# A change to a kernel

A Trainium2 kernel in raw Bass. Each change is traced through the code before it is run; then its result is given, and at the end why.

## The inputs

From the reference program:

~~~python
D_MODEL = 1024
BATCH = 1
SEQ = 256
DEPTH = 2
HEAD_DIM = 64
N_HEADS = D_MODEL // HEAD_DIM
D_MIX = N_HEADS * HEAD_DIM
H_A = N_HEADS // 2
H_B = N_HEADS - H_A
H_C = N_HEADS // 2
H_D = N_HEADS - H_C
D_FF = 256 * ((8 * D_MODEL + 3 * 256 - 1) // (3 * 256))
FFN_RES_WEIGHT = 0.5
Q_BLOCK = 128
MOBA_BLOCK = 256
MOBA_TOPK = 3
MOBA_Q_BLOCK = 64
DILATED_BRANCHES = ((128, 1), (512, 4), (2048, 16))
ROPE_THETA = 10000.0
RMS_EPS = 1e-6
N_EVEN = (DEPTH + 1) // 2
N_ODD = DEPTH // 2
DEPTH_2 = 1
NORM_EPS = 1e-6
PLE_DIM = 256
RW_HEADS = 8
RW_HEAD_DIM = 64
RW_WIDTH = RW_HEADS * RW_HEAD_DIM
RW_DECAY_LORA = 64
RW_ICLR_LORA = 64
RW_GATE_LORA = 128
RW_GN_EPS = 64e-5
RW_COLS = 3 * RW_WIDTH + 2 * RW_DECAY_LORA + 2 * RW_ICLR_LORA + RW_GATE_LORA
MLA_HEADS = 8
MLA_NOPE_DIM = 64
MLA_ROPE_DIM = 32
MLA_V_DIM = 64
MLA_QK_DIM = MLA_NOPE_DIM + MLA_ROPE_DIM
MLA_Q_RANK = 256
MLA_KV_RANK = 128
MLA_COLS = MLA_Q_RANK + MLA_KV_RANK + MLA_ROPE_DIM
N_BRANCHES = 2
def setup_inputs(seed=0):
    out = dict(first_inputs(seed))
    for name, value in second_inputs(seed + 1).items():
        if name != "x":
            out[name + "_2"] = value
    return out
def setup_inputs(seed=0):
    import zlib
    import numpy as np
    out = dict(_drawn_inputs(seed))
    spreads = {}
    factors = {'norm_ffn1': 2.891,
     'g_q_b': 7.936,
     'g_k_b': 8.0,
     'b_f': 3.716,
     'g_q_c': 6.557,
     'g_k_c': 6.888,
     'g_q_d': 8.0,
     'g_k_d': 8.0,
     'norm_ffn2': 3.442,
     'rw_w2_2': 64.0,
     'rw_a0_2': 3.967,
     'rw_k_k_2': 28.072,
     'rw_k_a_2': 8.646,
     'rw_gn_w_2': 26.584,
     'rw_gn_b_2': 64.0,
     'mla_g_qa_2': 8.0,
     'mla_g_kva_2': 5.497,
     'g_ple_2': 63.96,
     'rw_r_k_2': 5.367,
     'g_ffn_2': 8.0,
     'peer_u_2': 2.873}
    for name, (base, spread) in spreads.items():
        noise = np.random.default_rng([zlib.crc32(name.encode()), seed]).standard_normal(out[name].shape)
        drawn = base * np.exp(spread * noise) if base else spread * noise
        out[name] = __import__('jax').numpy.asarray(drawn.astype(out[name].dtype))
    for name, factor in factors.items():
        out[name] = (out[name] * factor).astype(out[name].dtype)
    return out
~~~

## The kernel

This version passes the check below. Parts that the changes do not touch are left out, as marked.

~~~python
from contextlib import ExitStack
import concourse.bass as bass
import numpy as np
from concourse import mybir
F32 = mybir.dt.float32
U32 = mybir.dt.uint32
F32R = mybir.dt.float32r
I32 = mybir.dt.int32
ACT = mybir.ActivationFunctionType
ALU = mybir.AluOpType
AX = mybir.AxisListType
P = 128
T = 256
D = 1024
KC = D // P
HD = 64
# ... lines 17 to 24 left out
VEC = {}
# ... lines 26 to 32 left out
    VEC[_name] = _n
    _n += _w
NVEC = _n
CON = {}
# ... lines 37 to 44 stand in the diff
NCON = _n
NFIRST = CON["ident"]
def constants():
    c = np.zeros((P, NCON), np.float32)
    def put(name, value):
        value = np.asarray(value, np.float32)
        c[: value.shape[0], CON[name] : CON[name] + value.shape[1]] = value
# ... lines 52 to 64 left out
    inv = (1.0 / (np.float32(10000.0) ** (np.arange(0, HD, 2, dtype=np.float32) / np.float32(HD)))).astype(np.float32)
    ang = (np.arange(T, dtype=np.float32)[:, None] * inv[None, :]).astype(np.float32).astype(np.float64)
    put("cos", np.tile(np.cos(ang).T, (4, 1)))
    put("sin", np.tile(np.sin(ang).T, (4, 1)))
    turn = np.zeros((P, P))
    for h in (0, HD):
        for j in range(32):
# ... lines 72 to 82 stand in the diff
    for l in range(6):
# ... lines 84 to 86 left out
        level[:, 1, l] = same & (row64 // n > col64 // n)
    put("level", level.reshape(P, -1))
# ... lines 89 to 96 stand in the diff
    return c
def pack_vectors(inputs):
    v = np.zeros((P, NVEC), np.float32)
    for name, at in VEC.items():
# ... lines 101 to 108 left out
def build(nc, A, out):
    ctx = ExitStack()
    with ctx:
        sb = lambda name, shape, dt=F32: ctx.enter_context(nc.sbuf_tensor(name + "_sb", shape, dt))
        sem = lambda name: ctx.enter_context(nc.semaphore(name))
        xT = sb("xT", [P, KC, T])
        xn_at = nc.sbuf_base
        xn = sb("xn", [P, KC, T])
        sq_at = nc.sbuf_base
        sq = sb("sq", [P, KC, T])
        RING = 6
        ring = sb("ring", [P, RING, 2048])
        con = sb("con", [P, NCON])
        vec = sb("vec", [P, NVEC])
        rstd = sb("rstd", [P, T])
        std = sb("std", [P, T])
# ... lines 125 to 130 left out
        bank = [ctx.enter_context(nc.psum_tensor(f"bank{b}", [P, 512], F32)) for b in range(8)]
        def view(at, *shape, dt=None):
            n = int(np.prod(shape))
            assert at + n <= ARENA
            v = arena[:, at : at + n]
            if dt is not None:
                v = v.bitcast(dt)
            names = "abcde"[: len(shape)]
            if len(shape) == 1:
                return v
            return v.rearrange(f"p ({' '.join(names)}) -> p {' '.join(names)}", **{n_: s for n_, s in zip(names[1:], shape[1:])})
        C = lambda name, w, off=0: con[:, CON[name] + off : CON[name] + off + w]
# ... lines 143 to 156 left out
        def S(name):
            if name not in named:
                named[name] = sem(name)
            return named[name]
# ... lines 161 to 201 left out
        def plan(label, b):
            fills[b] += 1
            assert label not in fill_of, label
            fill_of[label] = (b, fills[b])
        def fill_begin(pe, label):
            b, n = fill_of[label]
            if n > 1:
                pe.wait_ge(free[b], n - 1)
            return bank[b]
        def fill_end(ins, label):
            ins.then_inc(full[fill_of[label][0]], 1)
        def take(eng, label):
            b, n = fill_of[label]
            eng.wait_ge(full[b], n)
            return bank[b]
        def give(ins, label):
            ins.then_inc(free[fill_of[label][0]], 1)
# ... lines 219 to 221 left out
        def emptied(eng, label):
            b, n = fill_of[label]
            eng.wait_ge(free[b], n)
# ... lines 225 to 227 left out
            def link(self, eng, ins):
                ins.then_inc(self.s, 1)
                self.n += 1
                eng.wait_ge(self.s, self.n)
        at = {}
# ... lines 233 to 260 left out
        slot = lambda k, *shape: ring[:, k % RING, 0 : int(np.prod(shape))].rearrange("p (k n) -> p k n", k=shape[0])
# ... lines 262 to 269 left out
        rows = lambda w: w.rearrange("(k p) n -> p k n", p=P)
# ... lines 271 to 273 left out
        MIX = view(24064, KC, T)
        SQX = {n: view(0 if n in (1, 4) else 22016, KC, T) for n in range(6)}
# ... lines 276 to 279 left out
        MIXT = [view(12064 + 256 * j, 256) for j in range(2)]
# ... lines 281 to 298 left out
        QK_STEPS = (4, 6, 12, 14, 0, 2, 8, 10)
# ... lines 300 to 358 left out
        YM = view(7936, 4, T)
        YR = view(8960, 4, T)
# ... lines 361 to 364 left out
        KR = view(14624, T)
        CQN = view(14880, 2, T)
        CKVN = view(15392, T)
# ... lines 368 to 381 stand in the diff
        BT = view(14080, 8, 2, P)
# ... lines 383 to 444 left out
        HTOK = [spare[:, 2 * D : 3 * D], view(D, D)]
# ... lines 446 to 451 stand in the diff
        ask_of = lambda h, tb: (h, tb if h < EARLY_HEADS else BOTH)
# ... lines 453 to 464 stand in the diff
        SQT = view(6144, 8, P)
        GATE = view(3072, 8, P)
        QUAD = [slice(0, 4), slice(4, 8)]
        tokens_of = lambda tb: slice(tb * P, (tb + 1) * P)
        tail_step = lambda n, tb: 2 * tb + n - 8
# ... lines 470 to 487 left out
        for h in range(8):
            plan(("mq", h), h % 4)
# ... lines 490 to 497 stand in the diff
            for d in range(2):
# ... lines 499 to 555 left out
        for tb in range(2):
# ... lines 557 to 569 left out
        for tb in range(2):
# ... lines 571 to 584 left out
        def _(sp):
            def fetch(k, dst, src, i=0, wait=True):
                if wait and k >= RING:
                    who, n = freed(k - RING)
                    sp.wait_ge(who, n + RING * i)
                sp.dma_start(dst, src).then_inc(slot_loaded[k % RING], 16)
            def ffn(f):
                gate, up, down = ffn_w[f]
                def part(kind, g, i=0):
                    k = at["ffn", f] + place(kind, g)
                    n0 = i * 512 + g * 256
# ... lines 596 to 617 left out
            for l, w_in in ((0, A["w_in_ab"][0]), (1, A["w_in_cd"][0])):
                ffn(2 * l)
                for s in range(QKV_SLOTS):
                    n0 = 2 * D + 256 * s if s < 4 else QK_STEPS[s - 4] * P
                    fetch(at["qkv", l] + s, slot(at["qkv", l] + s, KC, 256), rows(w_in)[:, :, n0 : n0 + 256])
# ... lines 623 to 636 stand in the diff
# ... lines 637 to 660 left out
        def _(pe):
            owed = [0]
            owed_pairs = [0]
            def mm(dst, lhsT, rhs, start, stop_, loose=False):
                return pe.matmul(dst, lhsT, rhs, start=start, stop=stop_, skip_group_check=loose)
            def mm3(dst, w_hi, w_lo, x_hi, x_lo, start, stop_, loose=False):
                first = mm(dst, w_hi, x_hi, start, False, loose)
                mm(dst, w_lo, x_hi, False, False, loose)
                return first, mm(dst, w_hi, x_lo, False, stop_, loose)
            def release(ins):
                assert not (owed[0] and owed_pairs[0])
                for n, who in ((owed, slot_free), (owed_pairs, pair_used)):
                    if n[0]:
                        ins.then_inc(who, n[0])
                        n[0] = 0
            def have(k, i=0):
                pe.wait_ge(slot_loaded[k % RING], 16 * (k // RING + 1) + 16 * i)
            def norm(n):
                dst = fill_begin(pe, ("ssq", n))
# ... lines 680 to 744 left out
            OUT_EARLY = {0: ((0,), (4, 1), (5, 2)), 1: ((4, 5), (6, 7), (0, 1)), 2: ()}
# ... lines 746 to 802 left out
            def soft_scores(l, i):
# ... lines 804 to 806 left out
                for a, w, qb in WHOLE if l == 2 else BLOCKS:
# ... lines 808 to 813 stand in the diff
                        h, r = 2 * pair + e, slice(64 * e, 64 * e + 2)
                        ins = mm(b[e][:, a : a + w], FL[r, h, qb * P : (qb + 1) * P], FR[r, h, 0:w], False, True)
# ... lines 816 to 851 left out
            def soft_mixed(l, i):
                b = fill_begin(pe, ("mt", l, i))
                emptied(pe, ("ov", l, i))
                src = (MIXM if l == 2 else MIXT)[i % 2]
# ... lines 856 to 983 left out
# ... lines 984 to 994 stand in the diff
                    owed[0] += 1
                def chunks(i):
                    pe.wait_ge(split_ready, SPLIT0["in2", 0] + i + 1)
                    w = [part.rearrange("p (k n) -> p k n", k=KC) for part in (in2_hi(i), in2_lo(i))]
                    for half in range(2):
                        m = 2 * IN2_ORDER[i] + half
                        cols = slice(half * P, (half + 1) * P)
                        b = fill_begin(pe, ("u", m))
                        for kk in range(KC):
                            if i + half == 0:
                                pe.wait_ge(S("x2_ready"), kk + 1)
                            first, ins = mm3(b[:, 0:T], w[0][:, kk, cols], w[1][:, kk, cols], x2h[:, kk, :], xl[:, kk, :],
                                             kk == 0, kk == KC - 1)
                            if kk == 0:
                                release(first)
                        fill_end(ins, ("u", m))
                    owed_pairs[0] += 1
                rope_key()
                for i in range(3):
                    chunks(i)
# ... lines 1015 to 1023 stand in the diff
# ... lines 1024 to 1039 left out
            def latent_squares():
# ... lines 1041 to 1043 left out
                fill_end(mm(b[:, 0:T], C("ones", P), TMPM[:, 1, :], False, True), ("mssq", 0))
                b = fill_begin(pe, ("mssq", 1))
# ... lines 1046 to 1058 stand in the diff
                owed[0] += 1
                have(kq + 1)
# ... lines 1061 to 1081 stand in the diff
                pe.wait_ge(S("shifted"), 1)
# ... lines 1083 to 1109 left out
            def values():
                wkv = slot(at["mla"] + 1, 1, 1024)
# ... lines 1112 to 1121 left out
            def branch_part(branch, m):
                src = YM if branch else YR
# ... lines 1124 to 1285 left out
            def norm_block(tb):
                b = fill_begin(pe, ("ssq7", tb))
                for k in range(KC):
                    if k % 4 == 0:
                        pe.wait_ge(S("squares7"), 2 * tb + k // 4 + 1)
                    ins = mm(b[:, 0:P], C("ones", P), SQ7[tb][:, k, :], k == 0, k == KC - 1)
                    if k == 0:
                        release(ins)
                fill_end(ins, ("ssq7", tb))
            def experts():
                def scores(h, part):
                    b = fill_begin(pe, ("sc", h, part))
                    for c in range(2):
                        emptied(pe, ("pq", h, part, c))
                    for tb in blocks_of(part):
                        for c in range(2):
                            at_ = (2 * tb + c) * P
                            ins = mm(b[:, at_ : at_ + P], QP[:, qp_of(h, part, c), tokens_of(tb)], KEYS[:, 2 * h + c, :], True, True)
                    fill_end(ins, ("sc", h, part))
                def query(h, part, c):
# ... lines 1306 to 1309 left out
                    for kk in range(KC):
# ... lines 1311 to 1313 left out
                        if kk == 0:
                            release(ins)
# ... lines 1316 to 1325 stand in the diff
                        for k in range(4):
                            ins = pe.transpose(b[:, k * P : (k + 1) * P], xn[:, 4 * i + k, tokens_of(tb)], ident)
# ... lines 1328 to 1343 left out
                def weighted_rows(u):
                    tb, h = UNITS[u]
                    for e in range(16):
                        n = 16 * u + e
                        pe.wait_ge(S("diag_ready"), n + 1)
                        for half in range(2):
                            b = bank[2 * tb + half]
                            ins = mm(b[:, :], DG[n % ND], ROW[n % NR][:, D + 512 * half : D + 512 * half + 512],
                                     h + e == 0, h == 7 and e == 15)
# ... lines 1353 to 1364 stand in the diff
                                projection(m)
# ... lines 1366 to 1372 left out
                def square_sums(n, tb):
                    b = fill_begin(pe, ("tsum", n, tb))
                    for k in range(KC):
                        if k % 4 == 0:
                            pe.wait_ge(S("tail_squares"), 2 * tail_step(n, tb) + k // 4 + 1)
# ... lines 1378 to 1391 left out
                def last_side_gate():
# ... lines 1393 to 1405 left out
                    pe.wait_ge(S("tail_xn"), KC * tail_step(8, tb) + 8)
# ... lines 1407 to 1413 left out
                queries(1, 0)
# ... lines 1415 to 1420 stand in the diff
                        back(0)
# ... lines 1422 to 1444 left out
        def _(act):
# ... lines 1446 to 1631 left out
            def second_in():
                for k in range(KC):
                    act.wait_ge(xn_ready, KC * 6 + k + 1)
                    act.activation(x2h[:, k, :], xn[:, k, :], ACT.Copy).then_inc(S("x2h_ready"), 1)
                high_in2(1)
                act.dma_start(LORA[0], A["rw_w2_2"][0].rearrange("d l n -> (d l) n")).then_inc(S("lora_loaded"), 16)
# ... lines 1638 to 1644 stand in the diff
                        b = take(act, ("u", m))[:, 0:T]
                        if m >= 15:
                            give(act.activation(CKV if m == 17 else CQ[:, m - 15, :], b, ACT.Copy), ("u", m))
                            continue
                        if 8 <= m < 12:
                            act.wait_ge(S("shifted"), 1)
                        act.activation(US[:, m, :], b, ACT.Copy, scale=REST_MU[:, m : m + 1])
                        give(act.activation(U0[:, U0_AT(m), 1 : T + 1], b, ACT.Copy, scale=HALF_MU[:, m : m + 1]), ("u", m))
                    if i + 2 < IN2_SLOTS:
                        high_in2(i + 2)
# ... lines 1655 to 1659 left out
                act.activation(TMPM[:, 0:2, :], CQ, ACT.Square).then_inc(S("csq_ready"), 1)
                act.activation(TMPM[:, 2, :], CKV, ACT.Square).then_inc(S("csq_ready"), 1)
                chunks(2)
                for j, width in ((0, 256), (1, 128)):
                    b = take(act, ("mssq", j))
                    give(act.activation(TMPM[:, 3 + j, :], b[:, 0:T], ACT.Ln, bias=eps(0), scale=1.0 / width), ("mssq", j))
                for j in range(2):
# ... lines 1667 to 1678 stand in the diff
                chunks(4)
                chunks(5)
# ... lines 1681 to 1732 left out
            def recurrence():
# ... lines 1734 to 1794 left out
                act.dma_start(PIN, rows(A["pT"])).then_inc(S("p_loaded"), 16)
                act.dma_start(KEYS, A["sub_keys_t"].rearrange("h d k -> d h k")).then_inc(S("keys_loaded"), 16)
            def experts():
                def query_out(h, part, c):
# ... lines 1799 to 1806 stand in the diff
                        ins = act.activation(SC[tb][:, 2 * h : 2 * h + 2, :], sc[:, tb, :, :], ACT.Copy)
                    give(ins, ("sc", h, part))
# ... lines 1809 to 1821 stand in the diff
                    give(act.activation(std[:, tokens_of(tb)], b[:, 0:P], ACT.Ln, bias=eps(0), scale=1.0 / D), ("ssq7", tb))
                    emptied(act, ("ssq7", tb))
                    act.activation(rstd[:, tokens_of(tb)], std[:, tokens_of(tb)], ACT.Exp, scale=-0.5).then_inc(S("rstd7_ready"), 1)
                def sums_out(tb, halves=range(2)):
                    act.wait_ge(S("row_used"), 128 * (tb + 1))
                    for half in halves:
                        act.activation(ACC[tb][:, 512 * half : 512 * half + 512], bank[2 * tb + half][:, :],
                                       ACT.Copy).then_inc(S(f"sums_out{half}"), 1)
# ... lines 1830 to 1836 left out
                def root_of(n, tb):
# ... lines 1838 to 1841 left out
                    act.activation(rstd[:, tokens_of(tb)], std[:, tokens_of(tb)], ACT.Exp, scale=-0.5).then_inc(S("tail_rstd"), 1)
# ... lines 1843 to 1849 left out
                root7(0)
# ... lines 1851 to 1857 stand in the diff
                    act.wait_ge(S("best_known"), u + 1)
# ... lines 1859 to 1866 stand in the diff
                        n = 16 * u + e
                        row = slice(16 * h + e, 16 * h + e + 1)
# ... lines 1869 to 1886 left out
                        act.activation(WT[:, tb, row], DOTS[:, tb, row], ACT.Gelu).then_inc(S("gelu_ready"), 1)
                        act.wait_ge(S("gelu_ready"), n + 1)
                        act.activation(WT[:, tb, row], WT[:, tb, row], ACT.Copy, scale=PEX[:, tb, row]).then_inc(S("weight_ready"), 1)
                        act.wait_ge(S("weight_ready"), n + 1)
# ... lines 1891 to 1904 stand in the diff
                                for m in range(first, first + 4):
# ... lines 1906 to 1913 left out
                for i in range(2):
                    emptied(act, ("pg", 1, i))
                    act.activation(GATE[:, QUAD[i], :], GATE[:, QUAD[i], :], ACT.Sigmoid).then_inc(S("last_gate"), 1)
# ... lines 1917 to 1931 left out
        def _(dve):
# ... lines 1933 to 1945 left out
            def norm(n):
# ... lines 1947 to 2065 left out
            def layer(l):
# ... lines 2067 to 2090 left out
                    give(dve.tensor_tensor(rot, b[:, 0:512].rearrange("p (a b) -> p a b", a=2), table("sin"), ALU.mult),
                         ("rot", l, i))
                    link(dve.tensor_tensor(qk, qk, table("cos"), ALU.mult))
# ... lines 2094 to 2145 left out
                low(2 * l + 1, "gate", 0)
# ... lines 2147 to 2153 stand in the diff
                for k in range(KC):
                    dve.wait_ge(S("x2h_ready"), k + 1)
                    dve.tensor_tensor(xl[:, k, :], xn[:, k, :], x2h[:, k, :], ALU.subtract).then_inc(S("x2_ready"), 1)
# ... lines 2157 to 2159 left out
                dve.wait_ge(S("pos_loaded"), 16)
# ... lines 2161 to 2179 stand in the diff
                dve.wait_ge(S("mrstd_ready"), 1)
                for dst, src, g, j in ((CQN[:, 0, :], CQ[:, 0, :], V("mla_g_qa_2", 0), 3), (CQN[:, 1, :], CQ[:, 1, :], V("mla_g_qa_2", 1), 3),
                                       (CKVN, CKV, V("mla_g_kva_2"), 4)):
                    dve.scalar_tensor_tensor(out=dst, in0=src, scalar=g, in1=TMPM[:, j, :], op0=ALU.mult,
# ... lines 2184 to 2200 stand in the diff
                dve.wait_ge(S("shifted"), 2)
                for hp in range(4):
                    dve.tensor_scalar(KK[:, hp, :], US[:, 4 + hp, :], V("rw_k_k_2", hp), None, ALU.mult).then_inc(S("kk_ready"), 1)
# ... lines 2204 to 2216 stand in the diff
                    for d in range(2):
# ... lines 2218 to 2233 left out
            def latent():
# ... lines 2235 to 2247 left out
                def first():
# ... lines 2249 to 2362 left out
            def norm_block(tb):
                name, c0 = norm_g[7]
                dve.wait_ge(S("rstd7_ready"), tb + 1)
                for k in range(KC):
                    dve.scalar_tensor_tensor(out=xn[:, k, tokens_of(tb)], in0=xT[:, k, tokens_of(tb)], scalar=V(name, c0 + k),
                                             in1=rstd[:, tokens_of(tb)], op0=ALU.mult, op1=ALU.mult).then_inc(S("xn7_ready"), 1)
# ... lines 2369 to 2385 left out
            def best_sums(tb, heads):
# ... lines 2387 to 2400 left out
                count = C("count", 16).unsqueeze(1).broadcast_to([P, 16, 16])
# ... lines 2402 to 2415 left out
            def experts():
# ... lines 2417 to 2422 left out
                def chances(u):
                    tb, h = UNITS[u]
                    es = slice(16 * h, 16 * h + 16)
                    dve.wait_ge(S("gate_exp_ready"), u + 1)
                    link(dve.reciprocal(RINV[:, u : u + 1], SUMX[:, u : u + 1]))
                    dve.tensor_scalar(PEX[:, tb, es], PEX[:, tb, es], RINV[:, u : u + 1], None, ALU.mult).then_inc(S("chances_known"), 1)
                def back(tb):
                    for i in range(2):
                        b = take(dve, ("back", tb, i))
                        xs = xT[:, QUAD[i], tokens_of(tb)]
                        give(dve.tensor_tensor(xs, xs, b[:, 0:512].rearrange("p (a t) -> p a t", a=4), ALU.add), ("back", tb, i))
                def normed(n, tb):
                    name, c0 = norm_g[n]
                    dve.wait_ge(S("tail_rstd"), tail_step(n, tb) + 1)
                    for k in range(KC):
                        dve.scalar_tensor_tensor(out=xn[:, k, tokens_of(tb)], in0=xT[:, k, tokens_of(tb)], scalar=V(name, c0 + k),
                                                 in1=rstd[:, tokens_of(tb)], op0=ALU.mult, op1=ALU.mult).then_inc(S("tail_xn"), 1)
                def last_back():
                    tb, c0 = 1, VEC["g_ple_2"]
                    for i in range(2):
                        b = take(dve, ("back", tb, i))
                        xs = xT[:, QUAD[i], tokens_of(tb)]
                        give(dve.tensor_tensor(xs, xs, b[:, 0:512].rearrange("p (a t) -> p a t", a=4), ALU.add), ("back", tb, i))
                        emptied(dve, ("back", tb, i))
                        dve.tensor_tensor(xn[:, QUAD[i], tokens_of(tb)], xs, vec[:, c0 + 4 * i : c0 + 4 * i + 4].unsqueeze(2).broadcast_to([P, 4, P]),
                                          ALU.mult).then_inc(S("tail_xn"), 4)
# ... lines 2449 to 2464 stand in the diff
                        xs = xT[:, QUAD[i], tokens_of(tb)]
                        dve.tensor_tensor(xs, xs, GATE[:, QUAD[i], :], ALU.add).then_inc(S("tail_x"), 1)
                residual_block(0)
# ... lines 2468 to 2475 stand in the diff
                    for e in range(16):
# ... lines 2477 to 2493 left out
                        if u == 15 and e == 12:
                            normed(9, 0)
# ... lines 2496 to 2512 stand in the diff
                ffn(2 * l + 1, 3 * l + 2)
# ... lines 2514 to 2520 left out
        def _(pool):
# ... lines 2522 to 2542 left out
            for r in (0, 64):
                pool.dma_start(FL[r : r + 1, :, :], FG[0:8, 0, :]).then_inc(S("forget_ready"), 16)
# ... lines 2545 to 2551 stand in the diff
            pool.tensor_tensor(US[:, 4:8, :], US[:, 4:8, :], sq[:, 0:4, :], ALU.mult).then_inc(S("bonus_in_ready"), 1)
# ... lines 2553 to 2585 left out
def kernel(**inputs):
    import concourse.bacc as bacc
    from concourse.bass_utils import run_bass_kernel_spmd
    arrays = {}
    take = lambda name: np.ascontiguousarray(np.asarray(inputs[name]))
    arrays["xT"] = np.ascontiguousarray(take("x")[0].T)
    arrays["pT"] = np.ascontiguousarray(take("p_2")[0, 0].T)
# ... lines 2593 to 2603 stand in the diff
    nc = bacc.Bacc("TRN2", target_bir_lowering=False, num_devices=1)
# ... lines 2605 to 2612 left out
~~~

## The check

Each version is built for the chip and then run in the instruction-level simulator with its race detector on. The run must end, and the outputs must be finite and agree with the reference within bounds. A version can fail by a data race, a semaphore race, a deadlock, NaN or inf, wrong values, a read of memory that it has not written, or a refusal by the build. The simulator fills memory that was never written with NaN and refuses most reads of bytes that still belong to an earlier tile. The race detector takes semaphore waits and drains, with what follows from them, as order. Queue order serves between TensorE's matmuls and transposes, except in the row-tile case below; on another engine it does not order a compute instruction's write after an earlier compute instruction's read, whatever the distance. It also counts as data races, when nothing orders them, two engines on one PSUM bank and 32-partition quadrant, reads included; two matmuls from different row tiles of one tiling mode into one bank and quadrant; and two Pool instructions in which different Q7 cores both read or both write the same 16 partitions, the cores being counted from each operand's start partition. A wait on an engine's compute instruction covers its earlier compute instructions. Most reads of SBUF or PSUM bytes last written under another tensor's name are refused, padding included.

## Change 1, to the kernel above

~~~diff
--- before.py
+++ after.py
@@ -37,8 +37,8 @@
 _n = 0
 for _name, _w in (
     ("ones", 128), ("eps", 4), ("ident", 128), ("heads", 128), ("suffix", 128), ("after", 128), ("causal", 384),
-    ("dilated", 384), ("cos", 256), ("sin", 256), ("turn", 128), ("turn_mla", 32), ("seen", 512),
-    ("level", 2 * 6 * 64), ("eye", 64), ("inv", 1), ("count", 16), ("one", 1),
+    ("dilated", 384), ("cos", 256), ("sin", 256), ("turn", 128), ("seen", 512),
+    ("level", 2 * 6 * 64), ("eye", 64), ("inv", 1), ("quarter", 2), ("count", 16), ("one", 1),
 ):
     CON[_name] = _n
     _n += _w
@@ -72,11 +72,6 @@
             turn[h + 32 + j, h + j] = -1.0
             turn[h + j, h + 32 + j] = 1.0
     put("turn", turn)
-    turn = np.zeros((P, 32))
-    for j in range(16):
-        turn[64 + 16 + j, j] = -1.0
-        turn[64 + j, 16 + j] = 1.0
-    put("turn_mla", turn)
     put("seen", np.concatenate([row < col, row <= col, row > col, row >= col], 1))
     level = np.zeros((P, 2, 6, HD))
     row64, col64 = row % HD, np.arange(HD)[None, :]
@@ -89,8 +84,11 @@
     put("eye", row64 == col64)
     inv2 = (np.float32(10000.0) ** (-np.arange(0, 32, 2, dtype=np.float32) / np.float32(32))).astype(np.float32)
     v = np.zeros((P, 1))
-    v[64:96, 0] = np.tile(inv2, 2)
+    v[64:128, 0] = np.concatenate([inv2, inv2, -inv2, inv2])
     put("inv", v)
+    v = np.zeros((P, 2))
+    v[64:96, 0], v[64:96, 1] = 0.25, 0.5 * np.pi
+    put("quarter", v)
     put("eps", np.tile(np.array([[EPS, GN_EPS, 1e-24, 0.0]]), (P, 1)))
     put("count", np.tile(np.arange(16)[None, :], (P, 1)))
     put("one", np.ones((P, 1)))
@@ -368,14 +366,12 @@
         QM = view(3840, 8, T)
         KM = view(5888, 8, T)
         VM = view(8960, 2, 8, HD + 1)
-        COSM = std
-        SINM = view(13352, T)
+        TRIG = view(13352, T)
         PR2 = [view(15648 + 512 * j, 512) for j in range(6)]
         MIXM = [view(18720 + 256 * j, 256) for j in range(2)]
         PT2 = [view(13344 + 512 * j, 512) for j in range(4)]
         TMPM = view(25904, 8, T)
         ANG = view(7936, T)
-        ANG2 = view(8192, T)
         POSF = view(28160, T)
         POS = view(13096, T, dt=I32)
         AR = view(9984, 8, 2, 2, P)
@@ -446,6 +442,7 @@
         NR = len(ROW)
         UNITS = [(tb, h) for tb in range(2) for h in range(8)]
         SQSUM = SCR[:, 0, :]
+        XG = view(0, KC, P)
         EARLY_HEADS = 3
         BOTH = 2
         ASKED = [(0, 0), (1, 0), (2, 0), (0, 1), (1, 1), (2, 1)] + [(h, BOTH) for h in range(EARLY_HEADS, 8)]
@@ -453,12 +450,13 @@
         blocks_of = lambda part: (0, 1) if part == BOTH else (part,)
         span_of = lambda part: slice(0, T) if part == BOTH else slice(part * P, (part + 1) * P)
         qp_of = lambda h, part, c: 2 * (ASKED.index((h, part)) % 2) + c
-        LATE = {(u, e): ("query", 3 + u, BOTH, c) for u in range(1, 5) for e, c in ((7, 0), (15, 1))}
-        LATE[5, 15], LATE[6, 15] = ("ple", 0, 0, 0), ("ple", 4, 0, 0)
-        for j in range(2 * EARLY_HEADS):
-            LATE[0, 2 + j + (j > 4)] = ("query", j // 2, 1, j % 2)
-        LATE[0, 0], LATE[0, 9] = ("norm", 1, 0, 0), ("tokens", 1, 0, 0)
-        LATE[0, 11], LATE[0, 13] = ("query", EARLY_HEADS, BOTH, 0), ("query", EARLY_HEADS, BOTH, 1)
+        LATE = {}
+        for r, h in ((4, 0), (7, 1), (10, 2)):
+            LATE[r], LATE[r + 1], LATE[r + 2] = ("query", h, 1, 0), ("query", h, 1, 1), ("scores", h, 1, 0)
+        LATE[13] = ("tokens", 1, 0, 0)
+        for r, h in ((15, 3), (26, 4), (42, 5), (58, 6), (74, 7)):
+            LATE[r], LATE[r + 3], LATE[r + 4] = ("query", h, BOTH, 0), ("query", h, BOTH, 1), ("scores", h, BOTH, 0)
+        LATE[90], LATE[96] = ("ple", 0, 0, 0), ("ple", 4, 0, 0)
         PIN = view(25216, 2, T)
         KEYS = view(25728, 16, P)
         PLE = view(25728, 8, T)
@@ -490,8 +488,6 @@
         for h in range(8):
             plan(("mk", h), h % 4)
         plan_in2(4)
-        for j in range(5):
-            plan(("mrot", j), 4 + j % 2)
         for i in range(5, 8):
             plan_in2(i)
         for pair in range(2):
@@ -623,14 +619,14 @@
                 square(at["wo", l], A["w_out"][l], 4)
                 ffn(2 * l + 1)
             w2 = A["w_in_2"][0]
-            fetch(at["rope"], slot(at["rope"], KC, 32), rows(w2)[:, :, 2304:2336])
+            fetch(at["rope"], slot(at["rope"], KC, 64), rows(A["w_rope_2"]))
             def in2(i):
                 k, n0 = in2_slot(i), 256 * IN2_ORDER[i]
                 fetch(k, slot(k, KC, 256), rows(w2)[:, :, n0 : n0 + 256])
             for i in range(IN2_FIRST):
                 in2(i)
             k = at["mla"]
-            fetch(k, slot(k, 2, 768), rows(A["mla_w_qup_2"][0]))
+            fetch(k, slot(k, 2, 1024), rows(A["w_qup_2"]))
             fetch(k + 1, slot(k + 1, 1, 1024), rows(A["mla_w_kvup_2"][0]))
             for i in range(IN2_FIRST, IN2_SLOTS):
                 in2(i)
@@ -808,6 +804,8 @@
                     for e in range(2):
                         h = 2 * pair + e
                         ins = mm(b[e][:, a : a + w], q_of(l, h)[:, qb * P : (qb + 1) * P], k_of(l, h)[:, 0:w], True, not ext)
+                        if l == 2 and qb == 0:
+                            release(ins)
                         if qb == 1 and not ext:
                             fill_end(ins, ("s", l, i, e))
                     for e in range(2 if ext else 0):
@@ -984,11 +982,11 @@
             def second_in():
                 def rope_key():
                     have(at["rope"])
-                    w = slot(at["rope"], KC, 32)
+                    w = slot(at["rope"], KC, 64)
                     b = fill_begin(pe, ("u", 18))
                     for kk in range(KC):
                         pe.wait_ge(xn_ready, KC * 6 + kk + 1)
-                        ins = mm(b[64:96, 0:T], w[:, kk, :], xn[:, kk, :], kk == 0, kk == KC - 1)
+                        ins = mm(b[64:128, 0:T], w[:, kk, :], xn[:, kk, :], kk == 0, kk == KC - 1)
                         if kk == 0:
                             release(ins)
                     fill_end(ins, ("u", 18))
@@ -1015,9 +1013,7 @@
                 latent_squares()
                 chunks(3)
                 queries_keys()
-                chunks(4)
-                turns()
-                for i in range(5, 8):
+                for i in range(4, 8):
                     chunks(i)
                 lora()
                 chunks(8)
@@ -1046,13 +1042,13 @@
                 fill_end(mm(b[:, 0:T], C("ones", P), TMPM[:, 2, :], True, True), ("mssq", 1))
             def queries_keys():
                 kq = at["mla"]
-                wq, wkv = slot(kq, 2, 768), slot(kq + 1, 1, 1024)
+                wq, wkv = slot(kq, 2, 1024), slot(kq + 1, 1, 1024)
                 have(kq)
                 pe.wait_ge(S("cn_ready"), 3)
                 for h in range(8):
                     b = fill_begin(pe, ("mq", h))
                     for kk in range(2):
-                        ins = mm(b[0:96, 0:T], wq[:, kk, h * 96 : h * 96 + 96], CQN[:, kk, :], kk == 0, kk == 1)
+                        ins = mm(b[:, 0:T], wq[:, kk, h * P : (h + 1) * P], CQN[:, kk, :], kk == 0, kk == 1)
                         if h + kk == 0:
                             release(ins)
                     fill_end(ins, ("mq", h))
@@ -1061,21 +1057,6 @@
                 for h in range(8):
                     b = fill_begin(pe, ("mk", h))
                     fill_end(mm(b[0:64, 0:T], wkv[:, 0, h * P : h * P + 64], CKVN, True, True), ("mk", h))
-            def turns():
-                for j in range(5):
-                    b = fill_begin(pe, ("mrot", j))
-                    if j < 4:
-                        emptied(pe, ("mq", 2 * j))
-                        emptied(pe, ("mq", 2 * j + 1))
-                        src = QM[64:96, 2 * j : 2 * j + 2, :].rearrange("p a b -> p (a b)")
-                    else:
-                        emptied(pe, ("u", 18))
-                        src = KR[64:96, :]
-                    for n0 in range(0, 512 if j < 4 else T, T):
-                        ins = mm(b[64:96, n0 : n0 + T], C("turn_mla", 32)[64:96, :], src[:, n0 : n0 + T], True, True)
-                        if j + n0 == 0:
-                            release(ins)
-                    fill_end(ins, ("mrot", j))
             def lora():
                 pe.wait_ge(S("lora_loaded"), 48)
                 pe.wait_ge(S("lora_in_ready"), 2)
@@ -1316,10 +1297,10 @@
                     fill_end(ins, ("pq", h, part, c))
                     if c == 1:
                         owed[0] += part > 0
-                        scores(h, part)
                 def queries(h, part):
                     for c in range(2):
                         query(h, part, c)
+                    scores(h, part)
                 def tokens(tb):
                     for i in range(2):
                         b = fill_begin(pe, ("htok", 2 * tb + i))
@@ -1353,12 +1334,12 @@
                             if half == 0:
                                 release(ins)
                         ins.then_inc(S("row_used"), 1)
-                        if (u, e) in LATE:
-                            kind, m, part, c = LATE[u, e]
+                        if n in LATE:
+                            kind, m, part, c = LATE[n]
                             if kind == "query":
                                 query(m, part, c)
-                            elif kind == "norm":
-                                norm_block(m)
+                            elif kind == "scores":
+                                scores(m, part)
                             elif kind == "tokens":
                                 tokens(m)
                             else:
@@ -1415,6 +1396,7 @@
                 tokens(0)
                 out_block(1)
                 queries(2, 0)
+                norm_block(1)
                 for u in range(16):
                     weighted_rows(u)
                     if u == 8:
@@ -1638,7 +1620,7 @@
                 act.dma_start(LORA[1], A["rw_a2_2"][0].rearrange("d l n -> (d l) n")).then_inc(S("lora_loaded"), 16)
                 act.dma_start(LORA[2], A["rw_g2_2"][0]).then_inc(S("lora_loaded"), 16)
                 b = take(act, ("u", 18))
-                give(act.activation(KR[64:96, :], b[64:96, 0:T], ACT.Copy), ("u", 18))
+                give(act.activation(KR[64:128, :], b[64:128, 0:T], ACT.Copy), ("u", 18))
                 def chunks(i):
                     for half in range(2):
                         m = 2 * IN2_ORDER[i] + half
@@ -1667,12 +1649,11 @@
                     emptied(act, ("mssq", j))
                 act.activation(TMPM[:, 3:5, :], TMPM[:, 3:5, :], ACT.Exp, scale=-0.5).then_inc(S("mrstd_ready"), 1)
                 chunks(3)
-                act.wait_ge(S("angle_ready"), 2)
-                act.activation(SINM[64:96, :], ANG[64:96, :], ACT.Sin).then_inc(S("trig_ready"), 1)
-                act.activation(COSM[64:96, :], ANG2[64:96, :], ACT.Sin).then_inc(S("trig_ready"), 1)
+                act.wait_ge(S("angle_ready"), 1)
+                act.activation(TRIG[64:128, :], ANG[64:128, :], ACT.Sin).then_inc(S("trig_ready"), 1)
                 for h in range(8):
                     b = take(act, ("mq", h))
-                    give(act.activation(QM[0:96, h, :], b[0:96, 0:T], ACT.Copy), ("mq", h))
+                    give(act.activation(QM[:, h, :], b[:, 0:T], ACT.Copy), ("mq", h))
                 for h in range(8):
                     b = take(act, ("mk", h))
                     give(act.activation(KM[0:64, h, :], b[0:64, 0:T], ACT.Copy), ("mk", h))
@@ -1799,8 +1780,7 @@
                     cols = span_of(part)
                     b = take(act, ("pq", h, part, c))
                     give(act.activation(QP[:, qp_of(h, part, c), cols], b[:, cols], ACT.Copy), ("pq", h, part, c))
-                    if c == 0:
-                        return
+                def scores_out(h, part):
                     b = take(act, ("sc", h, part))
                     sc = b[:, 0:512].rearrange("p (t c k) -> p t c k", t=2, c=2)
                     for tb in blocks_of(part):
@@ -1809,13 +1789,14 @@
                 def queries_out(h, part):
                     for c in range(2):
                         query_out(h, part, c)
+                    scores_out(h, part)
                 def tokens_out(tb):
                     for i in range(2):
                         b = take(act, ("htok", 2 * tb + i))
                         give(act.activation(HTOK[tb][:, i * 512 : (i + 1) * 512], b[:, 0:512], ACT.Copy), ("htok", 2 * tb + i))
                 def squares7(tb):
                     for i in range(2):
-                        emptied(act, ("y", 2, 2 * tb + i))
+                        emptied(act, ("y", 2, 2 * tb + max(i, tb)))
                         act.activation(SQ7[tb][:, QUAD[i], :], xT[:, QUAD[i], tokens_of(tb)], ACT.Square).then_inc(S("squares7"), 1)
                 def root7(tb):
                     b = take(act, ("ssq7", tb))
@@ -1851,7 +1832,6 @@
                 queries_out(0, 0)
                 queries_out(1, 0)
                 tokens_out(0)
-                queries_out(2, 0)
                 def chances(u):
                     tb, h = UNITS[u]
                     act.preload_act_table(ACT.Exp)
@@ -1859,8 +1839,12 @@
                     act.activation(PEX[:, tb, 16 * h : 16 * h + 16], BV[:, tb, h, :], ACT.Exp, bias=NEGM[:, u : u + 1],
                                    accum_out=SUMX[:, u : u + 1]).then_inc(S("gate_exp_ready"), 1)
                     act.preload_act_table(ACT.Gelu)
+                chances(0)
+                act.preload_act_table_set("natural_log_exp_and_others")
                 squares7(1)
-                chances(0)
+                queries_out(2, 0)
+                root7(1)
+                act.preload_act_table(ACT.Gelu)
                 for u, (tb, h) in enumerate(UNITS):
                     act.wait_ge(S("chances_known"), u + 1)
                     for e in range(16):
@@ -1891,14 +1875,12 @@
                         if n >= ND:
                             act.wait_ge(S("row_used"), n - ND + 1)
                         act.activation(DG[n % ND], ident, ACT.Copy, scale=WT[:, tb, row]).then_inc(S("diag_ready"), 1)
-                        if (u, e) in LATE:
-                            kind, first, part, c = LATE[u, e]
+                        if n - 1 in LATE:
+                            kind, first, part, c = LATE[n - 1]
                             if kind == "query":
                                 query_out(first, part, c)
-                            elif kind == "norm":
-                                act.preload_act_table_set("natural_log_exp_and_others")
-                                root7(first)
-                                act.preload_act_table(ACT.Gelu)
+                            elif kind == "scores":
+                                scores_out(first, part)
                             elif kind == "tokens":
                                 tokens_out(first)
                             else:
@@ -2147,7 +2129,7 @@
                 low(2 * l + 1, "up", 0)
                 residual(("y", l), 3 * l + 2)
             def second_in():
-                r = slice(64, 96)
+                r, cos_of, sin_of = slice(64, 128), slice(64, 96), slice(96, 128)
                 dve.tensor_scalar(HALF_MU, vec[:, VEC["rw_mu_2"] : VEC["rw_mu_2"] + 15], 0.5, None, ALU.mult)
                 dve.tensor_scalar(REST_MU, vec[:, VEC["rw_mu_2"] : VEC["rw_mu_2"] + 15], -1.0, 1.0, ALU.mult, ALU.add)\
                    .then_inc(S("mu_ready"), 1)
@@ -2161,19 +2143,18 @@
                 link(dve.tensor_copy(POSF[r, :], POS[r, :]))
                 link(dve.tensor_scalar(POSF[r, :], POSF[r, :], C("inv", 1)[r, :], None, ALU.mult))
                 whole, hi, lo = 12582912.0, 6.28125, 0.0019353071795864769
-                def angle(dst, quarter):
-                    link(dve.tensor_scalar(dst[r, :], POSF[r, :], 1.0 / (2 * np.pi), quarter, ALU.mult, ALU.add))
+                def angle(dst):
+                    link(dve.tensor_scalar(dst[r, :], POSF[r, :], 1.0 / (2 * np.pi), C("quarter", 1)[r, :], ALU.mult, ALU.add))
                     link(dve.tensor_scalar(dst[r, :], dst[r, :], whole, None, ALU.add))
                     link(dve.tensor_scalar(dst[r, :], dst[r, :], -whole, None, ALU.add))
-                    link(dve.scalar_tensor_tensor(out=COSM[r, :], in0=dst[r, :], scalar=-hi, in1=POSF[r, :],
+                    link(dve.scalar_tensor_tensor(out=std[r, :], in0=dst[r, :], scalar=-hi, in1=POSF[r, :],
                                                   op0=ALU.mult, op1=ALU.add))
-                    link(dve.scalar_tensor_tensor(out=dst[r, :], in0=dst[r, :], scalar=-lo, in1=COSM[r, :],
+                    link(dve.scalar_tensor_tensor(out=dst[r, :], in0=dst[r, :], scalar=-lo, in1=std[r, :],
                                                   op0=ALU.mult, op1=ALU.add))
-                    link(dve.tensor_scalar(dst[r, :], dst[r, :], quarter * 2 * np.pi, 3.1415925, ALU.add, ALU.min))
+                    link(dve.tensor_scalar(dst[r, :], dst[r, :], C("quarter", 1, 1)[r, :], 3.1415925, ALU.add, ALU.min))
                     dve.tensor_scalar(dst[r, :], dst[r, :], -3.1415925, None, ALU.max).then_inc(S("angle_ready"), 1)
-                angle(ANG, 0.0)
+                angle(ANG)
                 low_in2(2)
-                angle(ANG2, 0.25)
                 low_in2(3)
                 shift(12, 15)
                 low_in2(4)
@@ -2184,17 +2165,14 @@
                                              op1=ALU.mult).then_inc(S("cn_ready"), 1)
                 low_in2(5)
                 low_in2(6)
-                dve.wait_ge(S("trig_ready"), 2)
+                dve.wait_ge(S("trig_ready"), 1)
                 dve.wait_ge(S("cn_ready"), 3)
-                sin2 = SINM[r, :].unsqueeze(1).broadcast_to([32, 2, T])
-                for j in range(4):
-                    b = take(dve, ("mrot", j))
-                    give(dve.tensor_tensor(TMPM[r, 2 * j : 2 * j + 2, :], b[r, 0:512].rearrange("p (a b) -> p a b", a=2), sin2, ALU.mult),
-                         ("mrot", j))
-                link(dve.tensor_tensor(QM[r, :, :], QM[r, :, :], COSM[r, :].unsqueeze(1).broadcast_to([32, 8, T]), ALU.mult))
-                for j in range(4):
-                    emptied(dve, ("mrot", j))
-                dve.tensor_tensor(QM[r, :, :], QM[r, :, :], TMPM[r, :, :], ALU.add).then_inc(S("mrope_ready"), 1)
+                for h in range(8):
+                    emptied(dve, ("mq", h))
+                eight = lambda rows_: TRIG[rows_, :].unsqueeze(1).broadcast_to([32, 8, T])
+                link(dve.tensor_tensor(TMPM[cos_of, :, :], QM[sin_of, :, :], eight(sin_of), ALU.mult))
+                link(dve.tensor_tensor(QM[cos_of, :, :], QM[cos_of, :, :], eight(cos_of), ALU.mult))
+                dve.tensor_tensor(QM[cos_of, :, :], QM[cos_of, :, :], TMPM[cos_of, :, :], ALU.add).then_inc(S("mrope_ready"), 1)
                 low_in2(7)
                 shift(4, 8)
                 dve.wait_ge(S("mrope_ready"), 1)
@@ -2204,13 +2182,11 @@
                 dve.tensor_scalar(REST, vec[:, VEC["rw_k_a_2"] : VEC["rw_k_a_2"] + 4], -1.0, 1.0, ALU.mult, ALU.add)\
                    .then_inc(S("rest_ready"), 1)
                 low_in2(8)
-                b = take(dve, ("mrot", 4))
-                give(dve.tensor_tensor(ANG[r, :], b[r, 0:T], SINM[r, :], ALU.mult), ("mrot", 4))
                 emptied(dve, ("u", 18))
-                link(dve.tensor_tensor(KR[r, :], KR[r, :], COSM[r, :], ALU.mult))
-                emptied(dve, ("mrot", 4))
-                dve.tensor_tensor(KM[r, :, :], KR[r, :].unsqueeze(1).broadcast_to([32, 8, T]),
-                                  ANG[r, :].unsqueeze(1).broadcast_to([32, 8, T]), ALU.add).then_inc(S("mrope_ready"), 1)
+                link(dve.tensor_tensor(ANG[cos_of, :], KR[sin_of, :], TRIG[sin_of, :], ALU.mult))
+                link(dve.tensor_tensor(KR[cos_of, :], KR[cos_of, :], TRIG[cos_of, :], ALU.mult))
+                dve.tensor_tensor(KM[cos_of, :, :], KR[cos_of, :].unsqueeze(1).broadcast_to([32, 8, T]),
+                                  ANG[cos_of, :].unsqueeze(1).broadcast_to([32, 8, T]), ALU.add).then_inc(S("mrope_ready"), 1)
                 filled(dve, ("lw", 0, 0))
                 dve.memset(DEC[:, :, :, 0:1], 0.0)
                 for pair in range(2):
@@ -2449,16 +2425,25 @@
                     dve.wait_ge(S("tail_squares"), 2 * tail_step(8, tb) + 2)
                     dve.tensor_reduce(SQSUM, SQT.rearrange("p k t -> p t k"), AX.X, ALU.add).then_inc(S("squares_added"), 1)
                     dve.wait_ge(S("tail_rstd"), tail_step(8, tb) + 1)
+                    final = VEC["g_final_2"]
                     for i in range(2):
                         b = take(dve, ("pg", tb, i))
                         give(dve.tensor_tensor(GATE[:, QUAD[i], :], b[:, 0:512].rearrange("p (a t) -> p a t", a=4),
                                                rstd[:, tokens_of(tb)].unsqueeze(1).broadcast_to([P, 4, P]), ALU.mult), ("pg", tb, i))
+                        dve.wait_ge(S("last_gate"), i + 1)
+                        link(dve.tensor_tensor(GATE[:, QUAD[i], :], GATE[:, QUAD[i], :], PLE[:, QUAD[i], tokens_of(tb)], ALU.mult))
+                        xs = xT[:, QUAD[i], tokens_of(tb)]
+                        dve.tensor_tensor(xs, xs, GATE[:, QUAD[i], :], ALU.add).then_inc(S("tail_x"), 1)
+                        dve.wait_ge(S("tail_x"), 2 * tb + i + 1)
+                        link(dve.tensor_tensor(XG[:, QUAD[i], :], xs, vec[:, final + 4 * i : final + 4 * i + 4].unsqueeze(2).broadcast_to([P, 4, P]),
+                                               ALU.mult))
+                    dve.wait_ge(S("tail_rstd"), tail_step(9, tb) + 1)
+                    for i in range(2):
+                        dve.tensor_tensor(xn[:, QUAD[i], tokens_of(tb)], XG[:, QUAD[i], :],
+                                          rstd[:, tokens_of(tb)].unsqueeze(1).broadcast_to([P, 4, P]), ALU.mult).then_inc(S("tail_xn"), 4)
                 def side(tb):
                     for i in range(2):
-                        if tb == 1:
-                            dve.wait_ge(S("last_gate"), i + 1)
-                        else:
-                            emptied(dve, ("pg", tb, i))
+                        emptied(dve, ("pg", tb, i))
                         for m in range(4):
                             emptied(dve, ("pp", 4 + m))
                         link(dve.tensor_tensor(GATE[:, QUAD[i], :], GATE[:, QUAD[i], :], PLE[:, QUAD[i], tokens_of(tb)], ALU.mult))
@@ -2468,8 +2453,8 @@
                 norm_block(0)
                 best(0)
                 best(1)
+                chances(0)
                 residual_block(1)
-                chances(0)
                 for j in range(2):
                     emptied(dve, ("htok", j))
                 for u, (tb, h) in enumerate(UNITS):
@@ -2496,17 +2481,15 @@
                         if e == 14 and u < 15:
                             chances(u + 1)
                         if u + 2 < 16:
-                            if e == 5:
+                            if e == 7:
                                 emptied(dve, ("sc", *ask_of(UNITS[u + 2][1], UNITS[u + 2][0])))
                                 best_keys(UNITS[u + 2][0], [UNITS[u + 2][1]])
-                            if e == 9:
+                            if e == 11:
                                 best_sums(UNITS[u + 2][0], [UNITS[u + 2][1]])
                                 rows_of(u + 2)
                 dve.wait_ge(S("row_used"), 256)
                 dve.tensor_copy(ACC[1][:, 0:512], bank[2][:, :]).then_inc(S("sums_out0"), 1)
                 last_back()
-                side(1)
-                normed(9, 1)
             for l in range(2):
                 ffn(2 * l, 3 * l)
                 layer(l)
@@ -2545,7 +2528,7 @@
                 pool.dma_start(FR[r + 1 : r + 2, :, :], FG[0:8, 1, :]).then_inc(S("forget_ready"), 16)
             residual_done(pool, 6)
             pool.wait_ge(S("masks_loaded"), 16)
-            pool.dma_start(POS[64:96, :], A["positions"].partition_broadcast(32)).then_inc(S("pos_loaded"), 16)
+            pool.dma_start(POS[64:128, :], A["positions"].partition_broadcast(64)).then_inc(S("pos_loaded"), 16)
             pool.wait_ge(S("ops_ready"), 2)
             link(pool.tensor_tensor(US[:, 4:8, :], KD[:, 0:4, :], KD[:, 4:8, :], ALU.add))
             pool.wait_ge(S("rk_ready"), 4)
@@ -2593,11 +2576,15 @@
     arrays["positions"] = take("positions_2")[0]
     keys = take("peer_sub_keys_2")[0].reshape(16, N_KEYS, P)
     arrays["sub_keys_t"] = np.ascontiguousarray(keys.transpose(0, 2, 1))
+    turned = lambda w: np.concatenate([w, w[..., 16:32], w[..., 0:16]], -1)
+    heads_up = take("mla_w_qup_2")[0].reshape(256, 8, 96)
+    arrays["w_qup_2"] = np.ascontiguousarray(np.concatenate([heads_up[..., :64], turned(heads_up[..., 64:])], -1).reshape(256, 1024))
+    arrays["w_rope_2"] = np.ascontiguousarray(turned(take("w_in_2")[0][:, 2304:2336]))
     arrays["peer_uv_2"] = np.concatenate([take("peer_u_2")[0], take("peer_v_2")[0]], 1)
     arrays["con"] = constants()
     arrays["vec"] = pack_vectors(inputs)
     for name in ("ffn1_w_gate", "ffn1_w_up", "ffn1_w_down", "ffn2_w_gate", "ffn2_w_up", "ffn2_w_down", "w_in_ab",
-                 "w_in_cd", "b_f", "w_out", "w_in_2", "rw_w2_2", "rw_a2_2", "rw_g2_2", "mla_w_qup_2", "mla_w_kvup_2",
+                 "w_in_cd", "b_f", "w_out", "w_in_2", "rw_w2_2", "rw_a2_2", "rw_g2_2", "mla_w_kvup_2",
                  "w_br_rwkv_2", "w_br_mla_2", "w_out_2", "peer_w_q_2", "w_ple_gate_2",
                  "w_ple_proj_2"):
         arrays[name] = take(name)
~~~

### Trace

1. Hunks in order.
- Constants: `turn_mla` removed, `quarter` (2 columns) added, `inv` widened to rows 64–127 with signs.
- Views: `TRIG` at 13352 replaces `SINM`; `COSM` and `ANG2` go; `XG = view(0, KC, P)` is new.
- `LATE` is rekeyed by row number n, with separate `scores` entries.
- `mrot` plans (banks 4, 5) and `turns()` go. The rope slot becomes 8×64 and the query slot 2×1024.
- PE: `release` added in `soft_scores`; rope output on partitions 64–127; `mq` on 128; `scores` split from `query`; `norm_block(1)` placed before the rows.
- ACT: KR, TRIG and QM copies widened; `scores_out` split; `chances(0)`, `squares7(1)`, `root7(1)` reordered; the late lookup uses n-1.
- DVE: angles, rotary, tail and `chances(0)` changed. Pool: POS on 64 partitions. Host: two new weight arrays.

2. Rotary arithmetic. The old matrix gave out[j] = -x[16+j] and out[16+j] = x[j]. `turned` appends x[16:32] and x[0:16], landing on rows 96–111 and 112–127. `inv` there is -inv2 and inv2, so the sine is negative on the first 16 and positive on the rest: the same signs. Rows 64–95 use 0.25 turn and π/2, giving cosine; rows 96–127 read zeros and give sine. The rope columns start at 1536+256+128+384 − 0 = 1920+384 = 2304, and 32 columns become 64. Heads become 64+32+32 = 128 columns, eight of them 1024. Values agree.

3. Shapes. The slots use 8×64 = 512 and 2×1024 = 2048 words of a 2048-word slot. `b[64:128, 0:T]` starts at partition 64 with 64 stationary columns. `C("quarter", 1, 1)` selects the second of two columns. The con table shrinks by 30 columns. A [P,1] scalar beside an immediate meets the scalar-operand description of the Trainium skill's "VectorE: DVE Perf Modes".

4. Are the new DVE operands legal? `TMPM[cos_of] = QM[sin_of] * eight(sin_of)` has both inputs starting at partition 96; only the output starts at 64. That skill page's hang rule concerns two SBUF inputs in different quadrants. The next multiply and add have both inputs at 64. The key path repeats the pattern with KR and TRIG at 96, then 64.

5. Who wrote those rows? ACT writes all QM rows after `take mq`, and DVE runs `emptied(dve, ("mq", h))` for all eight heads. KR rows 64–127 are copied before `u,18` is given, and DVE waits for that. POS rows 64–127 come by DMA, covered by `pos_loaded` 16. TRIG rows 64–127 follow `angle_ready` 1, and the reader waits for `trig_ready` 1; each has one increment now. `link` separates the TMPM write from the add, the KR multiply from its use, and the ANG write from its use.

6. Does removing `mrot` lose order for TRIG, which overlaps AR (9984–14079) and PT2? The last TRIG read is the KR multiply, which is linked, so later DVE instructions follow it; other engines can follow it through the second `mrope_ready`. PE lost `emptied mq` in `turns`, but `mrope_ready` follows DVE's own wait on all eight. `std` is now only a linked temporary.

7. Owed releases around the removal. After `chunks(3)` owed_pairs is 1 and the first mq matmul releases it. Then `owed[0] += 1`; the first matmul of `chunks(4)` releases that before its own pair is owed. `chunks(5)` releases pair 4. The assertion never sees both here. The new release in `soft_scores` is on qb 0, while `fill_end` is on qb 1, so one instruction does not take both; in-order matmuls make an earlier release of already issued reads sound.

8. Does the new start of the expert phase cycle? DVE: best(0), best(1), `chances(0)`, `residual_block(1)`. ACT: scores of heads 0 and 1, `tokens_out(0)`, `chances(0)`, then `squares7(1)`. ACT's chances needs best_known 1, given after scores it has already emptied. DVE's chances needs ACT's exponential, which needs PE's `tokens(0)`, printed before `out_block(1)`. So DVE reaches residual_block(1), y(2,3) empties, ACT squares, PE's `norm_block(1)` gets squares7 3 and 4. Between them, `queries_out(2,0)` serves PE's `queries(2,0)`. No cycle.

9. `max(i, tb)` makes both halves of squares7(1) wait for y(2,3). The old order waited for `queries_out(2, 0)` first, which implied all of `out_block(1)`; the stronger wait supplies that. Where `SQ7[1]` lies is left out. `root7(1)` precedes ACT's first diagonal, so PE row 0, waiting diag_ready 1, follows the ssq7 read.

10. The LATE schedule. First trip: PE queries head 0 at n=4 and 5, scores at 6. ACT copies c=0 after diagonal 5 and c=1 after diagonal 6. PE at 6 waits only for the latter. ACT empties the scores after diagonal 7, which needs no PE row beyond 6 provided ND is at least 1. Order stays heads 0, 1, 2, tokens at 13, head 3 at 15, 18, 19, as the old order, so per-bank counts keep their sequence.

11. Does DVE ask for scores too early? At u=1, e=7 (n=23) it waits for head 3: PE 19, ACT 20. At u=2, n=39: head 4, PE 30, ACT 31. At u=3, n=55: 46 and 47. At u=4, n=71: 62 and 63. At u=5, n=87: 78 and 79. All lie behind DVE's row. QP has two slots per part; query(h)'s full signal follows scores(h-2) in PE order, so ACT's overwrite is ordered. PLE overlaps KEYS, but the projections at 90 and 96 follow the last scores at 78.

12. The tail. For i=0 DVE gives pg(1,0), waits last_gate 1; ACT needs only `emptied pg(1,0)`, then moves to i=1, so the interleaving ends. tail_x was 2 after side(0); the new waits are 3 and 4. The removed pp waits were made earlier on DVE if `side(0)` ran, whose call is left out. tail_xn gains 4+4 = 8, reaching 32 as eight single increments did; each 4 covers written k values.

13. Is rstd overwritten while the GATE multiplies read it? Step 9's root needs the full sum of squares, hence both halves of xT; the second tail_x increment comes after both GATE multiplies. XG is linked before use, and xn is rewritten only after both pg takes, when PE has read the old xn. tail_step(9,1) is 3, so the wait is tail_rstd 4.

14. XG occupies words 0–1023, below HTOK[1] at 1024 and GATE at 3072. What else used 0–1023 is left out. DVE has waited row_used 256 and both back(1) empties by then, which finishes row, diagonal and sum readers.

15. Weighing. No printed line yields a fault. The riskiest new access is XG's write over an arena region with unseen earlier users; `dve.wait_ge(S("row_used"), 256)` and the back empties close the printed ones. The second is the widened QM read, closed by the eight `emptied` waits. Unseen aliases of SQ7[1] and XG leave some chance of a race. The forecast is a pass.

Verdict before the run: it passes the check (chance of passing: 77 in 100).

### Result

The version passed the check. It also gave the right result on a Trainium2 chip.

## Why change 1 passed

A near version failed with a data race:

~~~text
RaceCondition: Single-core race (core 0)
WRITE(arena_sb) without proper synchronization with prior op READ(arena_sb) which is PE instruction #10344, but this WRITE is only synchronized with PE instructions through #10319.
Prior Instruction I-8995 :  PE Matmult out=[dt.float32@bank3_set+384:[[512, 128], [1, 128]]] in=[dt.float32@arena_sb_set+128:[[28416, 128], [1, 128]], dt.float32@ring_sb_set+10368:[[12288, 128], [1, 128]]] start_tensor_calc=True stop_tensor_calc=False tile_size=(128, 128) tile_position=(0, 0) 
[cut]
~~~

From that version to this one:

~~~diff
--- before.py
+++ after.py
@@ -1797,5 +1797,5 @@
                 def squares7(tb):
                     for i in range(2):
-                        emptied(act, ("y", 2, 2 * tb + i))
+                        emptied(act, ("y", 2, 2 * tb + max(i, tb)))
                         act.activation(SQ7[tb][:, QUAD[i], :], xT[:, QUAD[i], tokens_of(tb)], ACT.Square).then_inc(S("squares7"), 1)
                 def root7(tb):
~~~

The place most easily broken is `squares7(1)`, which now runs ahead of `queries_out(2, 0)`. In the earlier kernel `queries_out(2, 0)` came first; PE issues `queries(2, 0)` after `out_block(1)`, so ACT had already waited past every read of that output block.

Moved forward, ACT has only its own `emptied` wait. With `2 * tb + i` the first half would wait for `("y", 2, 2)` alone, while PE may still be on `("y", 2, 3)`, reading its arena operand. The passing line, `2 * tb + max(i, tb)`, makes both halves for block 1 wait for index 3; block 0 keeps 0 and 1.

The near version differs in that line only. Its message reports a write to `arena_sb` ordered with PE only through #10319, against the read of #10344, which writes bank3 from column 384. The gap is 25: three 128-column groups of eight matmuls, then the first matmul of the fourth. That fits #10319 as the last of y(2,2), and #10344 as a later read in y(2,3). The writer is likely the ACT Square of the first half; the message names neither it nor `SQ7[1]`, whose address is left out.

The deciding rule comes from the check and the message: a write needs a semaphore wait that covers an earlier read on another engine.

The trace in hindsight. The forecast was right. Step 9 decided it: it saw that the old order had implied all of `out_block(1)` and that the stronger wait replaces it, though `SQ7[1]` was left out. Step 15 still ranked `XG` as the riskiest access; the near run points to `squares7`.

Step 10 is false at "PE at 6 waits only for the latter": `scores` empties both c = 0 and c = 1. The conclusion stands.

Step 14 is false at "What else used 0–1023 is left out": `SQX` for n = 1 and 4 is printed as `view(0, KC, T)`, covering 0–2047.

Steps 9, 12, 13 and 14 leaned partly on left-out lines. The result settles their open doubts over `SQ7[1]` and `XG` aliases for the check.

To carry over. When a write is moved ahead of a wait on the same engine, list every read on other engines that the wait also covered, and check that the write's own wait reaches the last of them, not only the half it consumes.
